# Modulated two-layer token mixer: chunked gated recurrence, then DFT depthwise convolution

A Trainium2 kernel in Tile, and a series of changes to it. Each change is traced through the code, then its result is given.

`start` normalises the tokens on ScalarE and VectorE, transposes them through the `uhs` PSUM banks into the eight `hp` tiles, and modulates them with shift and scale columns that TensorE makes from `mod_w`. Layer one projects r, k, v and gates as three-product hi/lo matmuls and runs a chunked recurrence over context and latent states in software-pipelined stages, spilling intermediates to DRAM tiles such as `psp` and `ysp`. Layer two forms its convolution in the DFT domain, with kernel spectra made early in `start` and parked in the DRAM tile `dwd`. Buffers come from tagged pools: tiles of one tag share `bufs` slots, and a slot passes on only when every access of its earlier tile is done. Semaphores follow from the traced reads and writes, while `tc.issue_after` and NoSync manual dependencies only add ordering.

## The inputs

The reference program's inputs, by name, type and shape:

~~~text
x: float32 [1, 512, 1024]
c: float32 [1, 1024]
ctx: float32 [1, 256, 1024]
c_ctx: float32 [1024]
mod_w: float32 [2, 1024, 3072]
mod_b: float32 [2, 3072]
g_pre: float32 [2, 1024]
g_post: float32 [2, 1024]
ev_w_in: float32 [1, 1024, 8192]
ev_w_out: float32 [1, 2048, 1024]
ev_mu_rkv: float32 [1, 3, 1024]
ev_mu_wa: float32 [1, 2, 1024]
ev_w0: float32 [1, 2, 1024]
ev_w1: float32 [1, 2, 1024, 64]
ev_w2: float32 [1, 2, 64, 1024]
ev_a0: float32 [1, 2, 1024]
ev_a1: float32 [1, 2, 1024, 64]
ev_a2: float32 [1, 2, 64, 1024]
ev_k_k: float32 [1, 1024]
ev_k_a: float32 [1, 1024]
ev_r_k: float32 [1, 2, 16, 64]
ev_lnx_w: float32 [1, 1024]
ev_lnx_b: float32 [1, 1024]
ev_sc_w: float32 [1, 3, 1024]
od_w_in: float32 [1, 1024, 6144]
od_dw_w: float32 [1, 31, 2048]
od_dw_b: float32 [1, 2048]
od_ln_w: float32 [1, 2048]
od_ln_b: float32 [1, 2048]
od_w_out: float32 [1, 2048, 1024]
~~~

## The kernel

This version passes the check below. Parts that the changes do not touch are left out, as marked.

~~~python
import math
from contextlib import ExitStack, nullcontext
import concourse.bass as bass
import concourse.tile as tile
from concourse import mybir
from concourse._compat import with_exitstack
F32 = mybir.dt.float32
F32R = mybir.dt.float32r
AF = mybir.ActivationFunctionType
ALU = mybir.AluOpType
PSUM = bass.MemoryType.PSUM
DRAM = bass.MemoryType.DRAM
P = 128
D = 1024
KT = 8
SEQ = 512
CTX = 256
TOK = CTX + SEQ
NPAIR = 8
CH = 64
NCTX = CTX // CH
NLAT = SEQ // CH
NCH = NCTX + NLAT
EC = 2048
NDFT = 79
NPROD = 119
LIGHT_AFTER = ((0, None, 0), (None, 1, 4))
HEAVY_AFTER = ((3, None, 3, 2), (5, None, None, None))
CONV_AFTER = (0, 2, 7, 6)
PA_ORDER = ((0, 1), (1, 0), (1, 1), (0, 0))
HEAVY = ("ANB", "ANBV")
STAGE = ("KLSMHVvF", "OPLSMHF", "OSPLMHFC")
FILL_R = (0, 0, 2, 3, 4, 4, 4, 4)
FILL_Z = (0, 1, 1, 1, 3, 3, 3, 3)
ZR = (slice(0, 64), slice(64, 128))
KAPPA = math.exp(-0.5)
RMS_EPS = 1e-6
LN_EPS = 1e-5
GN_EPS = 64e-5
COLS = ([("c", 8), ("c_ctx", 8)],
        [("g_pre0", 8), ("mod_b0", 24), ("mu_wa", 16), ("mu_rkv", 24), ("w0", 16), ("a0", 16), ("k_k", 8)],
        [("k_a", 8), ("r_k", 16), ("lnx_w", 8), ("lnx_b", 8), ("sc_w", 24), ("mod_b1", 24), ("g_pre1", 8),
         ("g_post", 16)],
        [("ln_w", 16), ("ln_b", 16)])
@with_exitstack
def kernel_body(ctx: ExitStack, tc: tile.TileContext, I: dict, out: bass.AP):
    nc = tc.nc
    V, S, G, T = nc.vector, nc.scalar, nc.gpsimd, nc.tensor
    def mm(o, lhsT, rhs, start, stop):
        env["pe"] = T.matmul(o, lhsT, rhs, start=start, stop=stop)
        return env["pe"]
    def mm3(o, ah, al, bh, bl, start, stop, go=mm):
        go(o, ah, bh, start, False)
        go(o, ah, bl, False, False)
        go(o, al, bh, False, stop)
    cp = ctx.enter_context(tc.tile_pool(name="cp", bufs=1))
    dp = ctx.enter_context(tc.tile_pool(name="dp", bufs=1, space=DRAM))
    def const(name, shape, dt=F32):
        return cp.tile(shape, dt, tag=name, name=name)
# ... lines 60 to 83 left out
    def col(nm, j, n=1):
        gi, off, _ = colpos[nm]
        return colt[gi][:, off + j : off + j + n]
    s2 = const("s2", [P, KT, 2])
    modc0 = const("modc0", [P, 16, 2])
    gsc0 = const("gsc0", [P, 8, 2])
# ... lines 90 to 93 left out
    ysp = dp.tile([16, P, SEQ], F32, tag="ysp", name="ysp")
    psp = dp.tile([NPAIR, 4, P, SEQ], F32, tag="psp", name="psp")
    x1d = dp.tile([4, P, D], F32, tag="x1d", name="x1d")
    h0d = dp.tile([NPAIR, P, P], F32, tag="h0d", name="h0d")
    dwd = dp.tile([NPROD, EC], F32, tag="dwd", name="dwd")
    gvd = dp.tile([2, D], F32, tag="gvd", name="gvd")
    ps = ctx.enter_context(tc.tile_pool(name="ps", bufs=1, space=PSUM))
    w_in = I["ev_w_in"][0]
    wo = I["ev_w_out"][0]
    ORDER = list(range(8, 16)) + list(range(8))
    env = {"lo": V, "first": False}
    def bank(name, tag):
        return ps.tile([P, 512], F32, tag=tag, name=name, bufs=2 if tag in ("at", "zo") else 1)
    def hilo(src, raw, hi, lo, eng=nc.sync):
        if eng:
            eng.dma_start(raw if len(src.shape) == 2 else raw.rearrange("p (k c) -> p k c", c=src.shape[2]), src)
        else:
            raw = src
        S.copy(hi, raw)
        env["lo"].tensor_tensor(out=lo, in0=raw, in1=hi, op=ALU.subtract)
        return hi, lo
    def outproj(m0, tags, ks, held, early=lambda k: (None, None, None), between={}):
        acc = [[bank(f"o{m0 + m}{n}", tags[2 * m + n]) for n in range(2)] for m in range(2)]
        for k in ks:
            y, yr, ws = early(k)
            if y is None:
                y = op.tile([P, 512], F32R, tag="y", name=f"y{m0}_{k}", bufs=4)
# ... lines 121 to 123 left out
            else:
                if yr is None:
                    yr = op.tile([P, 256], F32, tag="yr", name=f"yr{m0}_{k}", bufs=4)
                hilo(ysp[k, :, m0 * P : m0 * P + 2 * P], yr, yh, yl)
            if k not in held:
                if ws is None:
                    ws = [op.tile([P, D], F32, tag="wr", name=f"wr{m0}_{k}", bufs=3)] + [
                        op.tile([P, D], F32R, tag="w", name=f"w{x}{m0}_{k}", bufs=6) for x in "hl"]
                held[k] = hilo(wo[k * P : (k + 1) * P, :], *ws)
            wh, wl = held[k]
            for m in range(2):
                ms = slice(m * P, (m + 1) * P)
                for n in range(2):
                    ns = slice(n * 512, n * 512 + 512)
                    mm3(acc[m][n], yh[:, ms], yl[:, ms], wh[:, ns], wl[:, ns], k == ks[0], k == ks[-1])
            if k in between:
                between[k]()
        return acc
    l0, rs = ExitStack(), ExitStack()
    flip = {"mm": 0, "at": 0}
    I32 = mybir.dt.int32
    RMAGIC = float(0x5F3759DF - (1 << 22) - (1 << 31))
    def ps_mm(name):
        flip["mm"] ^= 1
        return ps.tile([P, 512], F32, tag=f"mm{flip['mm']}", name=name)
    def ps_at(name):
        return ps.tile([P, 512], F32, tag="at", name=name, bufs=2)
    cvp = l0.enter_context(tc.tile_pool(name="cvp", bufs=1, reuse_waits="tile"))
    hlp = rs.enter_context(tc.tile_pool(name="hlp", bufs=1, reuse_waits="tile", side="right"))
    wp = rs.enter_context(tc.tile_pool(name="wp", bufs=2, reuse_waits="tile", side="right"))
    wk = l0.enter_context(tc.tile_pool(name="wk", bufs=1, reuse_waits="tile"))
    NBUF = {"tmp": 3, "bon": 3, "AR": 6, "BK": 2, "BKt": 4, "UV": 2, "E": 2, "PC0": 4, "PC1": 4, "rnq": 2,
            "H": 2}
    SIZE = {"AR": D, "BK": 1536, "BKt": D, "UV": 2 * D, "O": 768, "X": D, "E": 4 * D, "P": 528, "H": 256, "HP": 256,
            "h0": 256, "PC0": 8, "PC1": 8, "rnq": 48, "xtmp": 144}
    def w(tag, name, dt=F32):
        return wk.tile([P, SIZE.get(tag, 512)], dt, tag=tag, name=name, bufs=NBUF.get(tag, 1))
    def ch3(t, x=CH):
        return t.rearrange("p (c x) -> p c x", x=x)
    def small(name, shape):
        return cvp.tile(shape, F32, tag=name, name=name)
# ... lines 165 to 174 left out
    mwB = [cvp.tile([P, SEQ], F32, tag=f"{t}{z}", name=f"mwb{t}{z}") for t in ("tanhl", "xal") for z in range(2)]
    lorl = []
    hlat = tuple(hlp.tile([P, KT, SEQ], F32R, tag=t, name=t) for t in ("hlh", "hll"))
    hlp.tile([P, 8], F32, tag="pad", name="padh")
    E0 = w("E", "hctx", F32R).rearrange("p (a k c) -> p a k c", a=2, k=KT)
    hch, hcl = E0[:, 0], E0[:, 1]
    E1 = w("E", "ectx")
    G.memset(sg[:, :, 0:66:65], 0.0)
    uhs = [ps.tile([P, 512], F32, tag=f"uh{i}", name=f"uh{i}") for i in range(2)]
    half = {}
    def hc(nmh, j):
        return hcol[:, half[nmh] + j : half[nmh] + j + 1]
    def start():
        def rows(gi, eng):
            rw = w(("P", "k_", "v_", "r_")[gi], f"rows{gi}")
            n_all = 0
            for nm, n in COLS[gi]:
                src = colsrc[nm]
                while len(src.shape) > 1:
                    src = src.rearrange("a b -> (a b)" if len(src.shape) == 2 else "a b c -> (a b c)")
                eng.dma_start(rw[n_all : n_all + n, 0:P], src.rearrange("(a b) -> a b", b=P))
                n_all += n
            return rw, n_all
        def turn(gi, rw, n_all):
            pt = ps_at(f"rowsT{gi}")
            T.transpose(pt[:, :n_all], rw[:n_all, 0:P], ident[:n_all, :n_all])
            V.tensor_copy(colt[gi], pt[:, :n_all])
        turn(0, *rows(0, nc.scalar))
        S.activation(s2[:, :, 0], col("c", 0, 8), AF.Silu)
        S.activation(s2[:, :, 1], col("c_ctx", 0, 8), AF.Silu)
        dft = w("xtmp", "dft")[:31, :NPROD]
        tokt = [w("AR", f"tok{j}") for j in range(6)]
        for j in range(6):
# ... lines 208 to 210 left out
        mws = [E1[:, D * q : D * q + D] for q in range(4)] + [w("X", "mw4"), uvt[1][:, D : 2 * D]]
        hp = [t[:, 0:D] for t in uvt] + [w(t, f"hp{k}")[:, 0:D] for k, t in enumerate(("BKt",) * 4 + ("BK",) * 2)]
        for j in range(6):
            rs = ss6[:, 8 + j : 9 + j]
            sq_ = S.activation(hp[7], tokt[j], AF.Square, accum_out=ss6[:, j : j + 1])
            S.activation(rs, ss6[:, j : j + 1], AF.Sqrt, bias=epsr[:, 0:1], scale=1.0 / D)
            V.reciprocal(rs, rs)
            V.tensor_scalar(out=tokt[j], in0=tokt[j], scalar1=rs, scalar2=None, op0=ALU.mult)
        nc.gpsimd.dma_start(dft, I["dft"])
        whs = []
        for n in range(4):
            ns = slice(n * 512, n * 512 + 512)
            dww = w("lwh", "dww3") if n == 3 else cvp.tile([P, SEQ], F32, tag=("cg", "yb", "gz")[n], name=f"dww{n}")
            nc.gpsimd.dma_start(dww[:31], I["od_dw_w"][0, :, ns])
            pw = ps_mm(f"pwh{n}") if n % 2 else uhs[n // 2]
            mm(pw[:NPROD], dft, dww[:31], True, True)
            wh = w(("kk", "kd", "a", "lwl")[n], f"wh{n}")
            with tc.issue_after(sq_.ins):
                S.copy(wh[:NPROD], pw[:NPROD])
            whs.append((ns, wh))
        rws = [rows(gi, nc.gpsimd) for gi in (1, 2, 3)]
        mods = I["mod_w"][0, :, 0 : 2 * D].rearrange("p (s a c) -> p s a c", s=2, a=2)
        def mod_half(a, at):
            mp = ps.tile([P, 512], F32, tag="zo", name=f"mp{a}", bufs=2)
            V.memset(mp[0:64], 0.0)
            mps = []
            for kt in range(KT):
                mw = mws[(at + kt) % 6].rearrange("p (s c) -> p s c", s=2)
                env["last"] = nc.sync.dma_start(mw, mods[kt * P : (kt + 1) * P, :, a])
                go = pinned()
                for q in range(2):
                    mp_ = go(mp[32 * q : 32 * q + 2, :], s2[:, kt, :], mw[:, q], kt == 0, kt == KT - 1)
                mps.append(mp_.ins)
            return mp, mps
        def mod_cols(a, mp):
            mrow = w("bon", f"mrow{a}")[0:64]
            V.tensor_copy(mrow[:, 0:256], mp[0:64, 0:256])
            S.copy(mrow[:, 256:512], mp[0:64, 256:512])
            mt = ps.tile([P, 512], F32, tag="zo", name=f"mt{a}", bufs=2)
            for j in range(4):
                T.transpose(mt[:, j * 64 : (j + 1) * 64], mrow[:, j * P : (j + 1) * P], ident[0:64, 0:64])
            sl = slice(4 * a, 4 * a + 4)
            V.tensor_tensor(out=modc0.rearrange("p (s k) b -> p s k b", s=2)[:, :, sl],
                            in0=mt[:, 0:256].rearrange("p (j s x) -> p s j x", j=4, s=2)[:, :, :, 0:2],
                            in1=col("mod_b0", 0, 16).rearrange("p (s k) -> p s k", s=2)[:, :, sl].unsqueeze(3)
                            .to_broadcast([P, 2, 4, 2]), op=ALU.add)
            V.scalar_tensor_tensor(out=gsc0[:, sl], in0=modc0[:, 8 + 4 * a : 12 + 4 * a, :], scalar=1.0,
                                   in1=col("g_pre0", 4 * a, 4).unsqueeze(2).to_broadcast([P, 4, 2]),
                                   op0=ALU.add, op1=ALU.mult)
        def turned(a, mps):
            for kt in range(4 * a, 4 * a + 4):
                for i, (j0, nj, o0) in enumerate(((0, 2, 1), (2, 4, 259))):
                    pt = uhs[i]
                    with tc.issue_after(mps[min(kt + 1, KT - 1)]):
                        for j in range(nj):
                            T.transpose(pt[:, j * P : (j + 1) * P], tokt[j0 + j][:, kt * P : (kt + 1) * P], ident)
                    (V.tensor_copy if i else S.copy)(hp[kt][:, o0 : o0 + nj * P], pt[:, : nj * P])
        def made(a):
            for kt in range(4 * a, 4 * a + 4):
                for (z, n, d0) in ((1, CTX, 1), (0, SEQ, 259)):
                    hv = hp[kt][:, d0 : d0 + n]
                    dh_, dl_ = (hch, hcl) if z else hlat
                    S.activation(dh_[:, kt, :], hv, AF.Identity, scale=gsc0[:, kt, z : z + 1], bias=modc0[:, kt, z : z + 1])
                    if z == 0 and kt % 2:
                        S.activation(hv, hv, AF.Identity, scale=gsc0[:, kt, z : z + 1], bias=modc0[:, kt, z : z + 1])
                    else:
                        V.tensor_scalar(out=hv, in0=hv, scalar1=gsc0[:, kt, z : z + 1],
                                        scalar2=modc0[:, kt, z : z + 1], op0=ALU.mult, op1=ALU.add)
                    V.tensor_tensor(out=dl_[:, kt, :], in0=hv, in1=dh_[:, kt, :], op=ALU.subtract)
        for kt in range(KT):
            for c0, cn in ((0, 1), (257, 2), (771, 1)):
                G.memset(hp[kt][:, c0 : c0 + cn], 0.0)
        mp, mps = mod_half(0, 0)
        with tc.issue_after(mps[2]):
            for gi in range(3):
                turn(gi + 1, *rws[gi])
        mod_cols(0, mp)
        turned(0, mps)
        turned(1, mps)
        with tc.issue_after(env["last"].ins):
            first_w["k0"] = load_w(8, "k0")
            first_w["k1"] = early_w(9, mws[2])
        mp, mps = mod_half(1, 3)
        made(0)
        mod_cols(1, mp)
        made(1)
        first_w["spectra"] = whs, mps[-1]
        V.tensor_scalar(out=omu, in0=col("mu_rkv", 0, 24), scalar1=-1.0, scalar2=1.0, op0=ALU.mult, op1=ALU.add)
        V.tensor_scalar(out=hmu, in0=col("mu_rkv", 0, 24), scalar1=0.5, scalar2=None, op0=ALU.mult)
        V.tensor_scalar(out=owa, in0=col("mu_wa", 0, 16), scalar1=-1.0, scalar2=1.0, op0=ALU.mult, op1=ALU.add)
        V.tensor_scalar(out=hwa, in0=col("mu_wa", 0, 16), scalar1=0.5, scalar2=None, op0=ALU.mult)
        V.tensor_scalar(out=hka, in0=col("k_a", 0, 8), scalar1=0.5, scalar2=None, op0=ALU.mult)
        V.tensor_scalar(out=oka, in0=hka, scalar1=-1.0, scalar2=1.0, op0=ALU.mult, op1=ALU.add)
        ho = 0
        for nmh, nh in (("w0", 16), ("a0", 16), ("lnx_w", 8), ("lnx_b", 8), ("sc_w", 24)):
            V.tensor_scalar(out=hcol[:, ho : ho + nh], in0=col(nmh, 0, nh), scalar1=0.5, scalar2=None, op0=ALU.mult)
            half[nmh] = ho
            ho += nh
        return hp
    def start_w1():
        w1 = []
# ... lines 312 to 322 left out
    def lora(hp, w1, between):
        pwl, pal = (ps.tile([P, 512], F32, tag="zo", name=n, bufs=2) for n in ("pwl", "pal"))
        pwc = ps_at("pwc")
        for kt in range(KT):
            h1 = hp[kt][:, 1:771]
            dh = w("AR", f"dh{kt}")[:, 0:770]
            V.tensor_tensor(out=dh, in0=hp[kt][:, 0:770], in1=hp[kt][:, 2:772], op=ALU.add)
            for (zi, pl) in ((0, pwl), (1, pal)):
                xw = E1[:, (2 * kt + zi) % 4 * D : (2 * kt + zi) % 4 * D + 770]
                S.activation(xw, h1, AF.Copy, scale=owa[:, zi * 8 + kt : zi * 8 + kt + 1])
                V.scalar_tensor_tensor(out=xw, in0=dh, scalar=hwa[:, zi * 8 + kt : zi * 8 + kt + 1], in1=xw,
                                       op0=ALU.mult, op1=ALU.add)
                lhs = w1[zi][kt // 4][:, kt % 4].rearrange("p a b -> p (a b)")
                mm(pl, lhs, xw[:, 258:770], kt == 0, kt == KT - 1)
                mm(pwc[:, zi * CTX : (zi + 1) * CTX], lhs, xw[:, 0:CTX], kt == 0 and zi == 0, kt == KT - 1 and zi == 1)
            if kt % 2:
                between()
        lorl.extend([cvp.tile([P, SEQ], F32R, tag=f"{t}{z}", name=f"{t}{z}") for z in range(2)] for t in ("tanhl", "xal"))
        S.activation(lorc[0], pwc[:, 0:CTX], AF.Tanh)
        S.copy(lorc[1], pwc[:, CTX : 2 * CTX])
        for i, pl in enumerate((pwl, pal)):
            t, th = w("tmp", f"lor{i}"), w("tmp", f"lorh{i}", F32R)
            S.activation(t, pl, AF.Copy if i else AF.Tanh)
            S.copy(th, t)
            for z in range(2):
                rows, hr, lr = (slice(64 * x, 64 * x + 64) for x in (z, i, 1 - i))
                S.copy(lorl[i][z][hr], th[rows])
                V.tensor_tensor(out=lorl[i][z][lr], in0=t[rows], in1=th[rows], op=ALU.subtract)
    def lo_for(nm):
        env["lo"] = V
    def w_half(src, name):
        raw = wp.tile([P, 512], F32, tag="wr", name="wr" + name, bufs=2)
        hi, lo = (wp.tile([P, 512], F32R, tag="w" + x, name=f"w{x}{name}", bufs=3) for x in "hl")
        with tc.high_priority() if env["first"] else nullcontext():
            return hilo(src, raw, hi, lo)
    def early_w(cb, raw):
        res = []
        for b in range(2):
            t = w("AR", f"wk1{b}", F32R)
            src = w_in[512 * b : 512 * b + 512, cb * P : (cb + 1) * P].rearrange("(k p) c -> p k c", p=P)
            res.append(hilo(src, raw[:, 512 * b : 512 * b + 512], t[:, 0:512], t[:, 512:1024]))
        return res
    def load_w(cb, name):
        lo_for(name)
        src = w_in[:, cb * P : (cb + 1) * P].rearrange("(k p) c -> p k c", p=P)
        return [w_half(src[:, 4 * b : 4 * b + 4, :], f"{name}{b}") for b in range(2)]
    def proj(wt, o, h):
        for kt in range(KT):
            ks = slice(kt % 4 * P, kt % 4 * P + P)
            wh, wl = wt[kt // 4]
            mm3(o, wh[:, ks], wl[:, ks], h[0][:, kt, :], h[1][:, kt, :], kt == 0, kt == KT - 1)
    def shifted(pl, res, p, which):
        j, n = which * 8 + p, pl.shape[1]
        S.activation(res, pl, AF.Copy, scale=omu[:, j : j + 1])
        V.scalar_tensor_tensor(out=res[:, 1:n], in0=pl[:, 0 : n - 1], scalar=hmu[:, j : j + 1],
                               in1=res[:, 1:n], op0=ALU.mult, op1=ALU.add)
        V.scalar_tensor_tensor(out=res[:, 0 : n - 1], in0=pl[:, 1:n], scalar=hmu[:, j : j + 1],
                               in1=res[:, 0 : n - 1], op0=ALU.mult, op1=ALU.add)
    def project(p, which, rc=None, between=None):
        nm = "rkv"[which] + str(p)
        wt = first_w.pop(nm) if nm in first_w else load_w(which * 8 + p, nm)
        if rc is not None:
            pc = (ps_at if nm in ("k0", "k1") else ps_mm)("pc" + nm)[:, :CTX]
# ... lines 386 to 393 left out
        rl = cvp.tile([P, SEQ], F32, tag=tag, name="l" + nm)
        shifted(pl, rl, p, which)
        nc.gpsimd.dma_start(psp[p, which], rl)
    def state(lat, x):
        ps_ = [x] if lat else [2 * x, 2 * x + 1]
        m = SEQ // len(ps_)
        return {"lat": lat, "nm": ("l" if lat else "c") + str(x), "p": x,
                "parts": [(p, slice(j * m, (j + 1) * m)) for j, p in enumerate(ps_)]}
    def prep_ctx(b, between=None, st=None, kinds=(1, 2), inner=None):
        st = st or state(False, b)
        for which in kinds:
            st["rkv"[which]] = t = w("rkv"[which] + "_", "rkv"[which] + st["nm"])
            for p, cs in st["parts"]:
                project(p, which, t[:, cs], inner)
                if between:
                    between()
        return st
    def prep_lat(p):
        st = state(True, p)
        st["H"] = w("h0", f"h0_{p}")[:, 0:P].rearrange("p (z x) -> p z x", z=2)
        for which in (1, 2, 0):
            t = w("rkv"[which] + "_", "rkv"[which] + st["nm"])
            nc.gpsimd.dma_start(t, psp[p, which])
            st["rkv"[which]] = t
        nc.gpsimd.dma_start(st["H"], h0d[p].rearrange("p (z x) -> p z x", z=2))
        return st
    def anchored(st, i):
        es = ExitStack()
        if st is not None and i is not None:
            for x in st["anc"][min(i, len(st["anc"]) - 1)]:
                es.enter_context(tc.issue_after(x))
        return es
    def rsqrt(y, hx, u):
        V.tensor_scalar(out=y.bitcast(I32), in0=hx.bitcast(I32), scalar1=-0.5, scalar2=RMAGIC, op0=ALU.mult, op1=ALU.add)
        for _ in range(3):
            V.tensor_tensor(out=u, in0=y, in1=y, op=ALU.mult)
            V.tensor_tensor(out=u, in0=u, in1=hx, op=ALU.mult)
            V.scalar_tensor_tensor(out=y, in0=u, scalar=1.5, in1=y, op0=ALU.subtract, op1=ALU.mult)
    def light(st, an=None):
        la = LIGHT_AFTER[an is not None and an["lat"]]
        with anchored(an, la[0]):
            light0(st)
        for z in range(2):
            with anchored(an, la[z + 1]):
                lightz(st, z)
    def light0(st):
        lat, nm, parts = st["lat"], st["nm"], st["parts"]
        k_, r_ = st["k"], st.get("r")
        if lat:
            raw = w("tmp", "lwr" + nm).rearrange("p (a z x) -> p a z x", a=2, z=2)
            ps_ = slice(st["p"] * P, st["p"] * P + P)
            for b in range(2):
                for i, src in enumerate((I["ev_w2"], I["ev_a2"])):
                    nc.gpsimd.dma_start(raw[64 * b : 64 * b + 64, i], src[0, :, :, ps_].rearrange("z r c -> r z c"))
            lwh = w("lwh", "lwh" + nm, F32R).rearrange("p (a z x) -> p a z x", a=2, z=2)
            lwl = w("lwl", "lwl" + nm, F32R).rearrange("p (a z x) -> p a z x", a=2, z=2)
# ... lines 450 to 458 left out
        def low_(i, z, name):
            pl = ps_at(name)
            if lat:
                mm(pl, lwh[:, i, z, :], lorl[i][z], True, False)
                mm(pl, lwl[:, i, z, :], lorl[i][z], False, True)
            else:
                rows = slice(64 * z, 64 * z + 64)
                for lw, (_, cs) in zip(lws, parts):
                    mm(pl[:, cs], lw[rows, i, :], lorc[i][rows, :], True, True)
            return pl
# ... lines 469 to 491 left out
    def buf(tag, st, z=0):
        key = (tag, st["lat"], st["p"] % 2, z)
        if key not in bufs:
            if tag == "E" and not st["lat"]:
                t = E1[:, st["p"] % 2 * 2 * D : st["p"] % 2 * 2 * D + 2 * D]
            else:
                t = w(tag, "%s%d%d%d" % key)
            bufs[key] = t.rearrange("p (h q x) -> p h q x", h=2, q=16) if tag == "E" else ch3(t, P)
        return bufs[key]
    def lightz(st, z):
# ... lines 502 to 521 left out
        PC = w(f"PC{z}", f"PC{nm}{z}")
# ... lines 523 to 537 left out
        AR = ch3(w("AR", f"AR{nm}{z}"), P)
        BK = ch3(w("BK", f"BK{nm}{z}"), 3 * CH)
# ... lines 540 to 556 left out
    def pinned(behind=()):
        prev = []
        def go(o, lhsT, rhs, start=True, stop=True, op=mm):
            e = op(o, lhsT, rhs, start, stop)
            if not prev:
                for x in behind:
                    tc.add_manual_dep(e.ins, x.ins.name,
                                      mybir.DependencyInfo(mybir.DependencyClass.Sync, mybir.DependencyReason.DATA),
                                      reason="both banks free")
            if prev:
                tc.add_manual_dep(e.ins, prev[-1].name,
# ... lines 568 to 572 left out
    def tr(o, a, idn, start, stop):
        return T.transpose(o, a, idn)
    def kb(BK, h, c):
        return BK[ZR[h], c, h * CH : h * CH + P]
    def heavy(st, an=None):
        ha = (None,) * 4 if an is None else HEAVY_AFTER[an["lat"]]
        lat, nm = st["lat"], st["nm"]
        UV = buf("UV", st)
        E = buf("E", st)
        st["UV"], st["E"], st["BKt"] = UV, E, [buf("BKt", st, z) for z in range(2)]
        def pa():
            for gi, (z, g) in enumerate(PA_ORDER if lat else ((0, 0), (1, 0))):
                with anchored(an, ha[gi if lat else 2 * gi]):
                    AR, BK = st["AR"][z], st["BK"][z]
# ... lines 587 to 598 left out
        def pb():
            for z in range(2):
                pbs = [ch3(ps_at(f"pb{nm}{z}{h}")) for h in range(2)]
                go = pinned(st["ev"] if lat else ())
                st["ev"] = []
                for c in range(NLAT):
                    for h in (1, 0):
                        go(pbs[h][:, c, :], kb(st["BK"][z], h, c), ident[ZR[h], ZR[h]], op=tr)
                for h in range(2):
                    st["ev"].append(S.copy(st["BKt"][z][:, :, ZR[h]], pbs[h]))
        def nt():
            for h in range(2):
                for b in range(2):
                    rs = slice(64 * (1 - h) + 32 * b, 64 * (1 - h) + 32 * b + 32)
                    S.copy(Nt[rs], E[rs, h, :, 32 * b : 32 * b + 32])
# ... lines 614 to 623 left out
        def po():
            if lat:
                bon = st["bon"]
                pb = ps_at("pbon" + nm)
                mm(pb, blk, bon, True, True)
                V.scalar_tensor_tensor(out=bon, in0=pb, scalar=0.5, in1=st["v"], op0=ALU.mult, op1=ALU.mult)
# ... lines 630 to 632 left out
    def solve(st):
        nm, E = st["nm"], st["E"]
        Xt = w("X", "X" + nm)
        X = Xt.rearrange("p (a b) -> p a b", b=32)
        Yt = w("Y", "Y" + nm)
        Y = Yt.rearrange("p (a b) -> p a b", b=16)
# ... lines 639 to 674 left out
    def chain_ctx(st, i):
        UV, E, BKt, AR, PC = (st[x] for x in ("UV", "E", "BKt", "AR", "PC"))
        nm, b, uh, H = st["nm"], st["p"], uhs[0], st.get("H")
        def four(t):
            return t[:, 0:256].rearrange("p (k x) -> p k x", x=CH)
        Hn = four(w("H", f"H{nm}_{i}"))
        st["H"] = Hn
        zo = ps.tile([P, 512], F32, tag="zo", name=f"zo{nm}_{i}", bufs=2)
# ... lines 683 to 698 left out
        def pc(k, i):
            return PC[k // 2][:, 4 * (1 - k % 2 if k // 2 else k % 2) + i :][:, 0:1]
        for k in range(4):
            if i == 0:
                h_ = V.tensor_scalar(out=Hn[:, k, :], in0=u4[:, k, :], scalar1=pc(k, i), scalar2=None, op0=ALU.mult)
            else:
                h_ = V.scalar_tensor_tensor(out=Hn[:, k, :], in0=u4[:, k, :], scalar=pc(k, i),
                                            in1=st["HP"][:, k, :], op0=ALU.mult, op1=ALU.add)
        st.setdefault("anc", []).append([e_.ins, u_.ins, h_.ins])
        if i == NCTX - 1:
            for j in range(2):
# ... lines 710 to 714 left out
    def scale_H(st, H, i):
        t = w("HP", f"HP{st['nm']}_{i}")[:, 0:P].rearrange("p (z x) -> p z x", z=2)
        for z in range(2):
            S.activation(t[:, z, :], H[:, z, :], AF.Copy, scale=st["PC"][z][:, i : i + 1])
        return t
    def chain_lat(st, i):
# ... lines 721 to 726 left out
        H, HP = st["H"], st["HP"]
        cs = (i, nch - 1 - i)
        O = st["O"]
        zo = ps.tile([P, 4, CH], F32, tag="zo", name=f"zo{nm}_{i}", bufs=2)
        hz = [(h, z) for z in range(2) for h in range(2)]
        oc = (2, 3) if i < nch // 2 else (3, 2)
        for h, z in hz[::-1]:
            m0_ = cmm(zo[ZR[1 - h], z, :], AR[z][ZR[h], cs[z], 0:CH], H[ZR[h], z, :], z == 1, False)
        st.setdefault("anchor", []).append(m0_.ins)
        for h, z in hz:
            cmm(zo[ZR[1 - h], z, :], E[ZR[h], h, z * nch + cs[z], 0:CH], UV[ZR[h], z * nch + cs[z], ZR[h]],
# ... lines 738 to 747 left out
        if i < nch - 1:
# ... lines 749 to 755 left out
            if i < nch - 2:
                st["HP"] = scale_H(st, Hn, i + 1)
        st.setdefault("anc", []).append([x.ins for x in (m0_, u_, h_) if x is not None])
        for h, z in hz:
            cmm(zo[ZR[1 - h], oc[z], :], E[:, h, z * nch + cs[z], CH:], UV[:, z * nch + cs[z], ZR[h]],
# ... lines 761 to 766 left out
    def gate(p, cb, nm):
        wt = load_w(cb + p, f"{nm}{p}")
        pz = ps_mm(f"p{nm}{p}")
        proj(wt, pz, hlat)
        g = cvp.tile([P, SEQ], F32, tag="gz", name=f"g{nm}{p}")
        S.activation(g, pz, AF.Tanh, scale=0.5)
        V.scalar_tensor_tensor(out=g, in0=g, scalar=1.0, in1=pz, op0=ALU.add, op1=ALU.mult)
        return g
    def finish(st):
# ... lines 776 to 778 left out
        rw = wk.tile([P, 32], F32, tag="orq", name=f"orq{p}")
        S.activation(ch3(sq), O3, AF.Square)
        V.tensor_reduce(rw[:, 0:8], ch3(sq), mybir.AxisListType.X, ALU.add)
        V.tensor_scalar(out=rw[:, 0:8], in0=rw[:, 0:8], scalar1=0.5 / CH, scalar2=0.5 * GN_EPS, op0=ALU.mult, op1=ALU.add)
        rsqrt(rw[:, 8:16], rw[:, 0:8], rw[:, 16:24])
        V.tensor_tensor(out=O3, in0=O3, in1=rw[:, 8:16].unsqueeze(2).to_broadcast([P, 8, CH]), op=ALU.mult)
        po = ps.tile([P, 512], F32, tag="zo", name=f"po{p}", bufs=2)
# ... lines 786 to 789 left out
        gz = w("tmp", f"gz{p}")
        nc.gpsimd.dma_start(gz, psp[p, 3])
        oT = st["bon"]
        V.scalar_tensor_tensor(out=oT, in0=po, scalar=hc("lnx_w", p), in1=oT, op0=ALU.mult, op1=ALU.add)
        V.scalar_tensor_tensor(out=oT, in0=oT, scalar=hc("lnx_b", p), in1=gz, op0=ALU.add, op1=ALU.mult)
        nc.gpsimd.dma_start(ysp[p], oT)
    def fill(p):
        project(p, 0)
        gz = gate(p, 24, "za")
        nc.gpsimd.dma_start(psp[p, 3], gz)
    def after(anchor):
        return tc.issue_after(anchor) if anchor is not None else nullcontext()
    def conv_branch(p, an=None):
        anchors = [None if an is None or x is None else an[x] for x in ((0, 2, 4, 6) if p == 7 else CONV_AFTER)]
        with after(anchors[0]):
            wt = load_w(40 + p, f"cg{p}")
            pcg = ps_mm(f"pcg{p}")
            proj(wt, pcg, hlat)
        cg = cvp.tile([P, SEQ], F32, tag="cg", name=f"cg{p}")
        S.copy(cg, pcg)
        with after(anchors[1]):
            wt = load_w(48 + p, f"xb{p}")
            pxb = ps_mm(f"pxb{p}")
            proj(wt, pxb, hlat)
        V.tensor_tensor(out=cx[:, :, 1:65], in0=ch3(pxb), in1=ch3(cg), op=ALU.mult)
        yb = cvp.tile([P, SEQ], F32, tag="yb", name=f"yb{p}")
        S.activation(ch3(yb), cx[:, :, 0:64], AF.Copy, scale=hc("sc_w", p))
        for j in (1, 2):
            V.scalar_tensor_tensor(out=ch3(yb), in0=cx[:, :, j : j + 64], scalar=hc("sc_w", 8 * j + p),
                                   in1=ch3(yb), op0=ALU.mult, op1=ALU.add)
        with after(anchors[2]):
            wt = load_w(32 + p, f"bg{p}")
            pbg = ps_mm(f"pbg{p}")
            proj(wt, pbg, hlat)
        V.tensor_tensor(out=yb, in0=pbg, in1=yb, op=ALU.mult)
        with after(anchors[3]):
            gz = gate(p, 56, "zb")
        V.tensor_tensor(out=yb, in0=yb, in1=gz, op=ALU.mult)
        nc.gpsimd.dma_start(ysp[8 + p], yb)
    first_w = {}
    hp = start()
    with tc.issue_after(env["last"].ins):
        first = hp, start_w1()
    lorc_ = w("bon", "lorc")
    lorc = [lorc_[:, 0:CTX], lorc_[:, CTX : 2 * CTX]]
    mws = [w(t, f"mwr{i}")[:, 0:512] for i, t in enumerate(("O", "lwh", "bon", "bon"))]
    mv = {"n": 0}
    def home(g, q):
        if g % 2:
            return mws[q]
        return mwB[q] if g < 8 else E1[:, 2 * D + 512 * q : 2 * D + 512 * q + 512]
    def rest():
        n = mv["n"]
        mv["n"] += 1
        if n:
            g = n - 1
            half_, kt = g // 8, g % 8
            if kt == 0:
                mv["acc"] = uhs[0] if half_ == 0 else ps.tile([P, 512], F32, tag="zo", name="mpb", bufs=2)
                V.memset(mv["acc"], 0.0)
            go = pinned()
            qs = (3, 2, 1, 0) if g % 2 else (0, 1, 2, 3)
            with tc.issue_after(env["pe"].ins):
                for q in qs:
                    with tc.high_priority() if q != qs[0] else nullcontext():
                        go(mv["acc"][32 * q : 32 * q + 2, :], s2[:, kt, :], home(g, q), kt == 0, kt == KT - 1)
            if kt == KT - 1:
                rested(half_, mv["acc"])
        for g in ((n + 1,) if n else (0, 1)):
            for q in ((0, 1, 2, 3), (3, 2, 1, 0))[g % 2] if g < 16 else ():
# ... lines 860 to 862 left out
                if g < 2:
                    with tc.issue_after(env["last"].ins):
                        nc.sync.dma_start(home(g, q), src)
                else:
                    nc.gpsimd.dma_start(home(g, q), src)
    def rested(half_, acc):
        row = w("HP", f"mrow{half_}")
# ... lines 870 to 877 left out
            V.tensor_tensor(out=dst.rearrange("p (q j) -> p q j", q=n), in0=src[:, u0 : u0 + n],
                            in1=bias.rearrange("p (q j) -> p q j", q=n), op=ALU.add)
        if half_ == 0:
            V.memset(acc, 0.0)
    def fills(x):
        for p in range(8):
            if FILL_R[p] == x:
                project(p, 0)
            if FILL_Z[p] == x:
                gz = gate(p, 24, "za")
                nc.gpsimd.dma_start(psp[p, 3], gz)
    sts = [prep_ctx(0, rest)]
    whs, behind = first_w["spectra"]
    with tc.issue_after(behind):
        for ns, wh in whs:
            d_ = nc.gpsimd.dma_start(dwd[0 : NPROD - 1, ns], wh[: NPROD - 1])
            tc.add_manual_dep(d_.ins, behind.name,
                              mybir.DependencyInfo(mybir.DependencyClass.Sync, mybir.DependencyReason.DATA),
                              reason="behind the modulation")
        nc.gpsimd.dma_start(dwd[NPROD - 1 : NPROD, :], I["od_dw_b"])
    lora(*first, rest)
    env["first"] = True
    light(sts[0])
    sts.append(prep_ctx(1, rest, kinds=(1,), inner=rest))
    heavy(sts[0])
    sts[0]["pv"]()
    solve(sts[0])
    prep_ctx(1, rest, st=sts[1], kinds=(2,), inner=rest)
    merge(sts[0])
    rest()
    light(sts[1])
    heavy(sts[1])
    sts[1]["pv"]()
    fills(0)
    for s in range(12):
# ... lines 913 to 923 left out
        for x in STAGE[(s >= 2) + (s >= 4)]:
# ... lines 925 to 947 left out
            elif x == "C":
                conv_branch(s - 3, st["anchor"])
                if s == 10:
                    rs.close()
                    op = rs.enter_context(tc.tile_pool(name="op", bufs=1, reuse_waits="tile", side="right"))
# ... lines 953 to 988 left out
    op.tile([P, 8], F32, tag="pad", name="pado")
    l0.close()
    with ExitStack() as l1:
        lp = l1.enter_context(tc.tile_pool(name="lp", bufs=1, reuse_waits="tile"))
        BUFS = {"wz": 4, "wa": 10, "wb": 10, "pt": 2, "xr": 8, "a": 4, "pr": 4, "raw": 3}
        def lt(tag, name, dt=F32):
            return (lq if tag in ("xr", "pr") else lp).tile([P, 512 if tag in ("a", "pr") else D], dt, tag=tag, name=name,
                                                            bufs=BUFS[tag])
        def split(src, name, tag):
            raw = lt("raw", name + "r")
            return hilo(src, raw, *(lt(tag, name + x, F32R) for x in "hl"))
        def big(name, shape, dt=F32):
            return lp.tile(shape, dt, tag=name, name=name)
        def dense(name):
            flip["mm"] = (flip["mm"] + 1) % 4
            return bank(name, ("mm0", "mm1", "uh0", "uh1")[flip["mm"]])
        def rstd(ssq, eps):
            r_ = S.activation(ssq[:, 2:3], ssq[:, 2:3], AF.Sqrt, bias=epsr[:, eps : eps + 1], scale=1.0 / D)
            V.reciprocal(ssq[:, 3:4], ssq[:, 2:3])
            return r_
        def gate_rows(layer):
            g = lq.tile([P, D], F32, tag="gg", name="gg1") if layer else lt("wz", "gg0")
            nc.gpsimd.dma_start(g, gvd[layer].unsqueeze(0).to_broadcast([P, D]))
            return g
        def post(m, pss, gg):
            xr = lt("wz", f"x{m}")
            nc.gpsimd.dma_start(xr, I["x"][0, m * P : (m + 1) * P, :])
            ssq = lp.tile([P, 4], F32, tag="ssq", name=f"ssqa{m}", bufs=4)
            t = lp.tile([P, D], F32, tag="pt", name=f"pta{m}", bufs=2)
# ... lines 1018 to 1021 left out
            for n in range(2):
                sl = slice(n * 512, n * 512 + 512)
                V.scalar_tensor_tensor(out=t[:, sl], in0=pss[n], scalar=ssq[:, 3:4], in1=gg[:, sl],
                                       op0=ALU.mult, op1=ALU.mult)
            ordered[:] = [r_.ins, V.tensor_tensor(out=xr, in0=xr, in1=t, op=ALU.add).ins]
            nc.sync.dma_start(x1d[m], xr)
            return xr
        def norm(m, x1):
            ssq = lp.tile([P, 4], F32, tag="ssq", name=f"ssqb{m}", bufs=4)
            xn = lp.tile([P, D], F32, tag="pt", name=f"xn{m}", bufs=2)
# ... lines 1032 to 1034 left out
            for k4 in range(2):
                pt = bank(f"h1t{m}{k4}", "at")
                hf = lt("a", f"hf{m}{k4}").rearrange("p (k c) -> p k c", c=P)
                for k in range(4):
                    kt = 4 * k4 + k
                    T.transpose(pt[:, k * P : (k + 1) * P], xn[:, kt * P : (kt + 1) * P], ident)
                for k in range(4):
                    kt = 4 * k4 + k
                    S.activation(hf[:, k, :], pt[:, k * P : (k + 1) * P], AF.Identity, bias=modc1[:, kt : kt + 1],
                                 scale=gsc1[:, kt : kt + 1])
                ms = slice(m * P, (m + 1) * P)
# ... lines 1046 to 1048 left out
        w1_in = I["od_w_in"][0]
        h1h = big("h1h", [P, KT, SEQ], F32R)
        h1l = big("h1l", [P, KT, SEQ], F32R)
        gg = gate_rows(0)
        ordered = []
        dfw = lt("a", "dfw")[:, :NPROD]
        dfc = big("dfc", [P, 256], F32R)
        dfh, dfl = dfc[:, :NPROD], dfc[:, NPROD : 2 * NPROD]
        dbe = big("dbe", [NPROD, 32])[:, 0:1]
        dinv = big("dinv", [NPROD, 64])
        nc.gpsimd.dma_start(dfw, I["dfw"])
        S.copy(dfh, dfw)
        V.tensor_tensor(out=dfl, in0=dfw, in1=dfh, op=ALU.subtract)
        nc.gpsimd.dma_start(dbe, I["dbe"])
        nc.gpsimd.dma_start(dinv, I["dinv"])
        def rows(m):
            norm(m, post(m, acc0[m], gg))
# ... lines 1066 to 1071 left out
        def dft_stages(n, m, ahl):
            pr = [lt("pr", f"pr{n}{m}{s}") for s in range(2)]
            def forward():
                px = [bank(f"px{n}{m}{s}", "zo") for s in range(2)]
                for s in range(2):
                    tp(px[s][:NPROD], dfh, ahl[s], True, False)
                for s in range(2):
                    tp(px[s][:NPROD], dfl, ahl[s], False, True)
                for s in range(2):
                    V.scalar_tensor_tensor(out=pr[s][:NPROD], in0=px[s][:NPROD], scalar=dbe[:, 0:1],
                                           in1=What[:, n * 512 : n * 512 + 512], op0=ALU.add, op1=ALU.mult)
            def back():
                pc = bank(f"pc{n}{m}", "at")
                for b in range(2):
                    bs = slice(256 * b, 256 * b + 256)
                    for s in range(2):
                        tp(pc[64 * s : 64 * s + 64, bs], dinv, pr[s][:NPROD, bs])
                cr = cres[m][n // 2][:, (n % 2) * 512 : (n % 2) * 512 + 512]
                S.copy(cr, pc)
                V.bn_stats(stats[:, m, n, :], cr)
# ... lines 1092 to 1095 left out
        def weights(n):
            for part, tag in ((1, "wa"), (0, "wb")):
                for kt in range(0, KT, 2):
                    c0 = part * EC + n * 512
                    src = w1_in[kt * P : (kt + 2) * P, c0 : c0 + 512].rearrange("(a p) c -> p a c", p=P)
                    w = split(src, f"wc{n}{part}{kt}", tag)
                    for q in range(2):
                        ws[part, kt + q] = [t[:, q * 512 : q * 512 + 512] for t in w]
        def products(n, m):
            ms = slice(m * P, (m + 1) * P)
            pp = []
            for part in (1, 0):
                pu = dense(f"pu{n}{m}{part}")
                for kt in range(KT):
                    wh, wl = ws[part, kt]
                    mm3(pu, h1h[:, kt, ms], h1l[:, kt, ms], wh, wl, kt == 0, kt == KT - 1, mm if n + m < 2 else tp)
                pp.append(pu)
                if late:
                    late.pop(0)()
            return pp
# ... lines 1116 to 1130 left out
        x1 = post(3, acc[1], gg)
        with tc.issue_after(ordered[0]), tc.issue_after(ordered[1]):
            first = gated(0, 0, pp)
        norm(3, x1)
        rs.close()
        lq = rs.enter_context(tc.tile_pool(name="lq", bufs=1, reuse_waits="tile", side="right"))
        What = lq.tile([NPROD, EC], F32, tag="What", name="What")
# ... lines 1138 to 1148 left out
        for m in range(4):
            mv = lp.tile([P, 4], F32, tag="mv", name=f"mv{m}", bufs=2)
# ... lines 1151 to 1185 left out
        lq.tile([P, 8], F32, tag="pad", name="padq")
# ... lines 1187 to 1189 left out
        ssqs = [lp.tile([P, 4], F32, tag="ssq", name=f"ssqc{m}", bufs=4) for m in range(4)]
        svs = [lp.tile([P, 2, 512], F32, tag="pt", name=f"sv{q}", bufs=2) for q in range(2)]
        KEEP = 4
# ... lines 1193 to 1196 left out
            def go(j, m):
                yh, yl = ys[j]
                ms = slice(m * P, (m + 1) * P)
                wh, wl = (t[:, (j % 2) * 512 : (j % 2) * 512 + 512] for t in wf[j // 2])
                mm3(acc[m], yh[:, ms], yl[:, ms], wh, wl, j == 0, j == 15)
# ... lines 1202 to 1228 left out
def _consts():
# ... lines 1230 to 1238 left out
    for h in range(2):
        k, b = (slice(64 * x, 64 * x + 64) for x in (h, 1 - h))
        m[:, h, 0, :64] = np.tile(i < j, (2, 1))
        m[:, h, 0, 64:] = np.tile(i <= j, (2, 1))
# ... lines 1243 to 1276 left out
_INS = ["x", "c", "ctx", "c_ctx", "mod_w", "mod_b", "g_pre", "g_post", "ev_w_in", "ev_w_out", "ev_mu_rkv",
        "ev_mu_wa", "ev_w0", "ev_w1", "ev_w2", "ev_a0", "ev_a1", "ev_a2", "ev_k_k", "ev_k_a", "ev_r_k",
        "ev_lnx_w", "ev_lnx_b", "ev_sc_w", "od_w_in", "od_dw_w", "od_dw_b", "od_ln_w", "od_ln_b", "od_w_out"]
def kernel(**inputs):
# ... lines 1281 to 1289 left out
    for name, a in every.items():
        a = _np.ascontiguousarray(a)
        arrays[f"in_{name}_dram"] = a
        aps[name] = nc.dram_tensor(f"in_{name}_dram", a.shape, _mybir.dt.from_np(a.dtype), kind="ExternalInput").ap()
    out = nc.dram_tensor("out_0_dram", (1, SEQ, D), F32, kind="ExternalOutput").ap()
# ... lines 1295 to 1299 left out
~~~

## The check

Each version is built for the chip and then run in the instruction-level simulator with its race detector on. The run must end, and the outputs must be finite and agree with the reference within bounds. A version can fail by a data race (a PSUM bank conflict among them), a semaphore race, a deadlock, NaN or inf, wrong values, a read of memory that it has not written, or a refusal by the build. The simulator fills memory that was never written with NaN and refuses most reads of bytes that still belong to an earlier tile. Tile gives a tile its slot at its first write; tiles of one tag take their slots in the order in which the code first writes them, while other ready work may be reordered; a deadlock over slots is found when the kernel is built.

## Change 1, to the kernel above

~~~diff
--- before.py
+++ after.py
@@ -229,6 +229,7 @@
                 S.copy(wh[:NPROD], pw[:NPROD])
             whs.append((ns, wh))
         rws = [rows(gi, nc.gpsimd) for gi in (1, 2, 3)]
+        first_w["spectra"] = whs
         mods = I["mod_w"][0, :, 0 : 2 * D].rearrange("p (s a c) -> p s a c", s=2, a=2)
         def mod_half(a, at):
             mp = ps.tile([P, 512], F32, tag="zo", name=f"mp{a}", bufs=2)
@@ -294,7 +295,6 @@
         made(0)
         mod_cols(1, mp)
         made(1)
-        first_w["spectra"] = whs, mps[-1]
         V.tensor_scalar(out=omu, in0=col("mu_rkv", 0, 24), scalar1=-1.0, scalar2=1.0, op0=ALU.mult, op1=ALU.add)
         V.tensor_scalar(out=hmu, in0=col("mu_rkv", 0, 24), scalar1=0.5, scalar2=None, op0=ALU.mult)
         V.tensor_scalar(out=owa, in0=col("mu_wa", 0, 16), scalar1=-1.0, scalar2=1.0, op0=ALU.mult, op1=ALU.add)
@@ -887,14 +887,9 @@
                 gz = gate(p, 24, "za")
                 nc.gpsimd.dma_start(psp[p, 3], gz)
     sts = [prep_ctx(0, rest)]
-    whs, behind = first_w["spectra"]
-    with tc.issue_after(behind):
-        for ns, wh in whs:
-            d_ = nc.gpsimd.dma_start(dwd[0 : NPROD - 1, ns], wh[: NPROD - 1])
-            tc.add_manual_dep(d_.ins, behind.name,
-                              mybir.DependencyInfo(mybir.DependencyClass.Sync, mybir.DependencyReason.DATA),
-                              reason="behind the modulation")
-        nc.gpsimd.dma_start(dwd[NPROD - 1 : NPROD, :], I["od_dw_b"])
+    for ns, wh in first_w["spectra"]:
+        nc.gpsimd.dma_start(dwd[0 : NPROD - 1, ns], wh[: NPROD - 1])
+    nc.gpsimd.dma_start(dwd[NPROD - 1 : NPROD, :], I["od_dw_b"])
     lora(*first, rest)
     env["first"] = True
     light(sts[0])
~~~

The stores of the four `wh` tiles and `od_dw_b` into `dwd` lose their `issue_after` block and, for the tiles, the manual dependency on the last modulation matmul; `first_w["spectra"]` now holds only `whs`. Two things are to be checked: whether each `wh` tile keeps its slot and values until its store has read it, and whether all rows of `dwd` land before layer two reads them.

`wh = w(("kk", "kd", "a", "lwl")[n], f"wh{n}")` uses four tags absent from `NBUF`, so each has one slot. Each tile is written by `S.copy(wh[:NPROD], pw[:NPROD])` and read by the store in `for ns, wh in first_w["spectra"]:`, traced between `prep_ctx(0, rest)` and `light(sts[0])`. `project` pops only names built from `"rkv"[which] + str(p)`, so the list survives, and its pairs fit the loop. The tracked write-then-read edge starts each store after its copy. The slot's release counts the store among the accessors, so a later tile of the tag waits for it. The modulation matmul behind which the stores stood neither writes `wh` nor touches `dwd`; that edge carried no data.

`dwd` is 119 by 2048. Four stores fill rows 0 to 117 in blocks of 512 columns, and the fifth fills row 118. All five are traced ahead of layer two, whose tracked read waits for their completion semaphores; the Trainium skill, "DMA: Bandwidth & Descriptors", makes the full count the sign that the data has landed.

Verdict: it passes the check.

Result: the version passed the check.

## Change 2, on top of change 1

~~~diff
--- before.py
+++ after.py
@@ -262,10 +262,10 @@
             for kt in range(4 * a, 4 * a + 4):
                 for i, (j0, nj, o0) in enumerate(((0, 2, 1), (2, 4, 259))):
                     pt = uhs[i]
-                    with tc.issue_after(mps[min(kt + 1, KT - 1)]):
+                    with tc.issue_after(mps[min(2 * (kt % 4) + 2, KT - 1)]):
                         for j in range(nj):
                             T.transpose(pt[:, j * P : (j + 1) * P], tokt[j0 + j][:, kt * P : (kt + 1) * P], ident)
-                    (V.tensor_copy if i else S.copy)(hp[kt][:, o0 : o0 + nj * P], pt[:, : nj * P])
+                    S.copy(hp[kt][:, o0 : o0 + nj * P], pt[:, : nj * P])
         def made(a):
             for kt in range(4 * a, 4 * a + 4):
                 for (z, n, d0) in ((1, CTX, 1), (0, SEQ, 259)):
~~~

In `turned`, the transposes for each `kt` but 7 are queued behind a different matmul of `mps`, and both copies into `hp` now run on `S`. Two things are to be checked: whether every new anchor in `mps` can issue without needing the transposes queued behind it, and whether each `uhs` bank is copied out to `hp` before the next transposes overwrite it.

`2 * (kt % 4) + 2`, capped by `KT - 1`, selects `mps[2]`, `mps[4]`, `mps[6]` and `mps[7]` for kt 0 to 3, and the same four for kt 4 to 7. Both calls of `turned` receive the list of `mod_half(0, 0)`. Its matmuls read `s2` and `mws[(at + kt) % 6]` with at = 0 and write `mp`; kt 6 and 7 reload `mws[0]` and `mws[1]` once the matmuls of kt 0 and 1 are done. `mws[2]`, which `early_w` borrows, is last used there at kt = 2, so `mps[7]` waits for no `wk1` tile. Every anchor issues without the transposes behind it.

Each `uhs[i]` is one tile. The transposes fill 256 columns of it for nj = 2 and 512 for nj = 4, and `S.copy` reads the same `pt[:, : nj * P]`. A tracked edge puts the copy after them, and another holds the next kt's transposes until the copy has read. The Trainium skill, "PSUM — Partial Sum Buffer", lets ScalarE read PSUM. Columns 1 to 256 and 259 to 770 of `hp[kt]` are filled without overlap.

Verdict: it passes the check.

Result: the version passed the check.

## Change 3, on top of change 1

~~~diff
--- before.py
+++ after.py
@@ -287,7 +287,6 @@
                 turn(gi + 1, *rws[gi])
         mod_cols(0, mp)
         turned(0, mps)
-        turned(1, mps)
         with tc.issue_after(env["last"].ins):
             first_w["k0"] = load_w(8, "k0")
             first_w["k1"] = early_w(9, mws[2])
~~~

The call `turned(1, mps)` after `turned(0, mps)` is removed, leaving one call of `turned` in `start`. Two things are to be checked: whether the token columns of `hp[4]` to `hp[7]` hold transposed tokens before `made(1)` reads them, and whether the `AR` slots of `tokt` pass to the `wk1` tiles only after every needed read of the tokens.

`turned(a, mps)` covers `range(4 * a, 4 * a + 4)`, so the remaining call with a = 0 fills `hp[0]` to `hp[3]`. `hp` is two `uvt` slices followed by the tiles `hp0` to `hp5`, so `hp[4]` is the tile `hp2`. Its only earlier write is `G.memset(hp[kt][:, c0 : c0 + cn], 0.0)` at columns 0, 257, 258 and 771. At kt = 4, `made(1)` begins with `hv = hp[kt][:, d0 : d0 + n]`, columns 1 to 256, and its first `S.activation` reads them. No transpose has filled them: this is a read of unwritten memory. On a chip those columns would hold no transposed tokens either. `hp[7]` is a second fault, since it still holds the squares from `S.activation(hp[7], tokt[j], AF.Square, ...)`; `made(1)` takes kt = 4 first.

The `AR` slots are released after the transposes of kt 0 to 3, anchored at `mps[1]` to `mps[4]` of the first half, so the `wk1` tiles do get slots. They get them with token columns 512 to 1023 never transposed, which is the same omission.

Verdict: it reads memory that it has not written, or goes out of bounds.

Result: the version read memory that it had not written, or went out of bounds.

~~~text
RuntimeError: Attempt to read data for sbuf tensor hp2_151 (id: 54) accessed memory that's uninitialized
~~~
